# A change to a kernel

A Trainium2 kernel in Tile. Each change is traced through the code before it is run; then its result is given, and at the end why.

## The inputs

From the reference program:

~~~python
D_MODEL = 2048
BATCH = 1
SEQ = 256
DEPTH = 1
GRID_W = 64
CTX_LEN = 256
HEAD_DIM = 128
N_HEADS = D_MODEL // HEAD_DIM
N_KV_HEADS = N_HEADS // 4
WINDOW = 128
BLOCK = 128
C_CONV = D_MODEL
CONV_K = 31
FFN_HIDDEN = -(-8 * D_MODEL // (3 * 256)) * 256
ROPE_BASE = 10000.0
ALPHA = (2.0 * DEPTH) ** 0.25
BETA = (8.0 * DEPTH) ** -0.25
EPS = 1e-6
NEG_INF = -1e30
Q_COLS = N_HEADS * HEAD_DIM
KV_COLS = N_KV_HEADS * HEAD_DIM
OFF_K = Q_COLS
OFF_V = OFF_K + KV_COLS
OFF_GLU = OFF_V + KV_COLS
OFF_GATE = OFF_GLU + 2 * C_CONV
IN_COLS = OFF_GATE + 2 * D_MODEL
kernel_name = 'hybrid_gqa_conformer_dit_layer'
_first_inputs = setup_inputs
_narrow_inputs = setup_inputs
~~~

The reference program's inputs, by name, type and shape:

~~~text
x: float32 [1, 256, 2048]
c: float32 [1, 2048]
ctx: float32 [1, 256, 2048]
c_ctx: float32 [2048]
w_mod: float32 [1, 2048, 12288]
b_mod: float32 [1, 12288]
w_in: float32 [1, 2048, 11264]
attn_sink: float32 [1, 16]
conv_w: float32 [1, 31, 2048]
conv_b: float32 [1, 2048]
conv_norm_g: float32 [1, 2048]
conv_norm_b: float32 [1, 2048]
w_attn_proj: float32 [1, 2048, 2048]
w_conv_proj: float32 [1, 2048, 2048]
w_out: float32 [1, 2048, 2048]
ln1_g: float32 [1, 2048]
ln1_b: float32 [1, 2048]
w_ffn_in: float32 [1, 2048, 11264]
w_ffn_out: float32 [1, 5632, 2048]
ln2_g: float32 [1, 2048]
ln2_b: float32 [1, 2048]
~~~

## The kernel

This version passes the check below. Parts that the changes do not touch are left out, as marked.

~~~python
from contextlib import ExitStack
import numpy as np
import concourse.bass as bass
import concourse.tile as tile
from concourse import mybir
from concourse._compat import with_exitstack
F32 = mybir.dt.float32
F32R = mybir.dt.float32r
AF = mybir.ActivationFunctionType
OP = mybir.AluOpType
AX = mybir.AxisListType
ET = mybir.EngineType
PSUM = bass.MemoryType.PSUM
P = 128
SEQ = 256
D = 2048
KT = D // P
H = 16
HKV = 4
G = H // HKV
DH = 128
NK = 512
FF = 5632
NF = FF // P
TAPS = 31
PAD = TAPS // 2
GRID_W = 64
ALPHA = 2.0 ** 0.25
EPS = 1e-6
NEG = -1e30
SCALE = DH ** -0.5
OFF_K = H * DH
OFF_V = OFF_K + HKV * DH
OFF_A = OFF_V + HKV * DH
OFF_GT = OFF_A + D
OFF_GA = OFF_GT + D
OFF_GC = OFF_GA + D
# ... lines 38 to 45 stand in the diff
    c = np.zeros((P, 1028), np.float32)
    c[:, 0:128] = np.eye(P, dtype=np.float32)
    t = np.arange(SEQ)
    n = DH // 4
    inv = (np.float32(10000.0) ** (-np.arange(n, dtype=np.float32) / np.float32(n))).astype(np.float32)
    pos = np.stack([t // GRID_W, t % GRID_W], 1).astype(np.float32)
    ang = pos[:, :, None] * inv
# ... lines 53 to 68 left out
def layer(ctx, tc, x, c, cx, c_ctx, w_mod, b_mod, w_in, attn_sink, conv_w, conv_b, conv_norm_g, conv_norm_b,
          w_attn_proj, w_conv_proj, w_out, ln1_g, ln1_b, w_ffn_in, w_ffn_out, ln2_g, ln2_b, consts, out):
    nc = tc.nc
    pe, act, dve, sp = nc.tensor, nc.scalar, nc.vector, nc.sync
    cp = ctx.enter_context(tc.tile_pool(name="cp", bufs=1))
    sb = ctx.enter_context(tc.tile_pool(name="sb", bufs=1))
    pp = ctx.enter_context(tc.tile_pool(name="pp", bufs=1, space=PSUM))
    ctx.enter_context(tc.manual_schedule(engines={ET.PE, ET.SP}))
    def t16(shape, name, dt=F32):
        return sb.tile(shape, dt, name=name, tag="t16", bufs=7)
    def t8(shape, name, dt=F32):
        return sb.tile(shape, dt, name=name, tag="t8", bufs=2)
    def sg(name, shape=(P, 512), dt=F32):
        return sb.tile(list(shape), dt, name=name, tag="sg", bufs=6)
    def small(n, name):
        return sb.tile([P, n], F32, name=name, tag="small" + name, bufs=2)
    def mm(name):
        return pp.tile([P, 512], F32, name=name, tag="mm", bufs=4)
    def aux(name):
        return pp.tile([P, 512], F32, name=name, tag="aux", bufs=2)
    def big(name):
        return pp.tile([P, 2, 512], F32, name=name, tag="big", bufs=1)
    flip = [0, True]
    def copy(o, i):
        flip[0] ^= 1
        if flip[0] or not flip[1]:
            act.activation(o, i, AF.Copy)
        else:
            dve.tensor_copy(o, i)
    def hi_lo(hi, lo, src):
        act.activation(hi, src, AF.Copy)
        dve.tensor_sub(lo, src, hi.bitcast(F32))
    cst = cp.tile([P, 1028], F32, name="cst")
    ident = cst[:, 0:128]
    ones = cst[:, 896:1024]
    sel = cst[:, 1024:1026]
# ... lines 105 to 125 left out
    vT = cp.tile([P, 112], F32, name="vT")
    cwT = cp.tile([P, 496], F32, name="cwT")
    csil = cp.tile([P, KT, 32], F32, name="csil")
    ones_d = cp.tile([P, P], F32, name="ones_d")
    shv = cp.tile([P, KT, 2], F32, name="shv")
    scv = cp.tile([P, KT, 2], F32, name="scv")
    mvx = cp.tile([P, 2, 2], F32, name="mvx")
    rsx = cp.tile([P, 2], F32, name="rsx")
    mvc = cp.tile([P, 2, 2], F32, name="mvc")
    rsc = cp.tile([P, 2], F32, name="rsc")
    mod2 = cp.tile([P, 2, KT], F32, name="mod2")
    AB = cp.tile([P, 2, KT], F32, name="AB")
    conv_bT, cn_gT, cn_bT, ln1_gT, ln1_bT = (vT[:, 32 + 16 * i:48 + 16 * i] for i in range(5))
    def rstd(r, var, tmp):
        dve.tensor_scalar(tmp[0], var, EPS, None, op0=OP.add)
# ... lines 141 to 145 left out
    def row_stats(xt, mv, r, name):
        st = sb.tile([P, 2, 4, 6], F32, name="st" + name, tag="st", bufs=2)
        for t in range(2):
            for q in range(4):
                dve.bn_stats(st[:, t, q, :], xt[:, t, 512 * q:512 * (q + 1)])
            dve.bn_aggr(mv[:, t, :], st[:, t])
        tm = small(4, "rs")
        rstd(r, mv[:, :, 1], (tm[:, 0:2], tm[:, 2:4]))
    units = []
    done = {}
    class Unit:
        pass
    def unit(kind, src, work, post=None, shape=(P, 4, 512)):
        u = Unit()
        u.kind, u.src, u.work, u.post, u.shape = kind, src, work, post, list(shape)
        u.after, u.keep = [], False
        units.append(u)
        return u
    def wsrc(w, k0, c0, nk=4, ncol=512):
        return w[k0 * P:(k0 + nk) * P, c0:c0 + ncol].rearrange("(k p) n -> p k n", p=P)
    def emit_load(u, i):
        if u.kind == "call":
            u.src()
            return
        u.raw = sb.tile(u.shape, F32, name=f"raw{i}", tag="raw", bufs=LOADS)
        sp.dma_start(u.raw, u.src)
    def emit_split(u, i):
        if u.kind != "w":
            return
        nk, nc_ = u.shape[1:]
        h = max(1, nk // 2)
        u.hi, u.lo = [], []
        if u.keep:
            t = t16([P, 2, nk, nc_], f"hl{i}", F32R)
        for a in range(0, nk, h):
            if u.keep:
                hi, lo = t[:, 0, a:a + h], t[:, 1, a:a + h]
            else:
                hi = sb.tile([P, h, nc_], F32R, name=f"hi{i}_{a}", tag="whi", bufs=2 * SPLITS)
                lo = sb.tile([P, h, nc_], F32R, name=f"lo{i}_{a}", tag="wlo", bufs=2 * SPLITS)
            with tc.high_priority(offset=URGENT):
# ... lines 187 to 206 stand in the diff
            cs = slice(P * ct, P * ct + P)
            o = ps[ct // 2][:, 256 * (ct % 2):256 * (ct % 2) + 256]
            if True:
                k = k0 + ki
                l = last and ki == 3
                pe.matmul(o, u.hi[ki][:, cs], xh[:, k, :], start=first and ki == 0 and ct % 2 == 0, stop=False,
# ... lines 213 to 219 stand in the diff
            def work(u, q=q):
                if q == 0:
                    st["ps"] = [mm(f"{name}{i}") for i in range(2)]
                if not late:
                    mul(st["ps"], x2[0], x2[1], 4 * q, u, q == 0, q == 3)
                    return
                held.append(u)
                mul([st["ps"][0]], x2[0], x2[1], 4 * q, u, q == 0, q == 3, (0,))
                if q == 3:
# ... lines 229 to 239 stand in the diff
        def __getitem__(self, i):
            return self.v[i]
    hT, hcT, aT, yT, mT, h2T = (Lazy() for _ in range(6))
    env = {}
    def load_x(src, name):
        xt = t16([P, 2, D], name)
        for t in range(2):
            sp.dma_start(xt[:, t, :], src[P * t:P * t + P, :])
        env[name] = xt
    def norm_x(name, mv, r):
        xt = env[name]
        row_stats(xt, mv, r, name)
        for t in range(2):
            dve.tensor_scalar(xt[:, t, :], xt[:, t, :], mv[:, t, 0:1], r[:, t:t + 1], op0=OP.subtract, op1=OP.mult)
        xT = t16([P, KT, SEQ], name + "T")
        for k2 in range(KT // 2):
            ps = mm(f"{name}t{k2}").rearrange("p (k s) -> p k s", k=2)
            for i in range(2):
                for t in range(2):
                    k = 2 * k2 + i
                    pe.transpose(ps[:, i, P * t:P * t + P], xt[:, t, P * k:P * k + P], ident)
            copy(xT[:, 2 * k2:2 * k2 + 2, :], ps)
        env[name + "T"] = xT
    def vectors():
        ps = aux("cps")
        pe.transpose(ps[:, 0:32], cc, ident[0:32, 0:32])
        dve.memset(csil, 0.0)
        act.activation(csil[:, :, 0:2], ps[:, 0:32].rearrange("p (s k) -> p k s", s=2), AF.Silu)
    def vectors2():
        ps = mm("vps")
        pe.transpose(ps[:, 0:112], v1[0:112], ident[0:112, 0:112])
        dve.tensor_copy(vT, ps[:, 0:112])
        ps = mm("vps2")
        for i in range(4):
            n = 128 if i < 3 else 112
            pe.transpose(ps[:, P * i:P * i + n], v2[0:n, i, :], ident[0:n, 0:n])
# ... lines 276 to 327 stand in the diff
        cb = rope_c[:, t, :].unsqueeze(1).to_broadcast([P, G, DH])
        dve.tensor_tensor(dv, v, cb, OP.mult)
        t2 = sg("rope")
        pv = ps.rearrange("p (h a f e) -> p h a f e", h=G, a=2, f=2)
        tv = t2.rearrange("p (h a f e) -> p h a f e", h=G, a=2, f=2)
        sv = rope_s[:, t, :].rearrange("p (a f e) -> p a f e", a=2, f=2)
        for f in range(2):
            sbk = sv[:, :, f, :].unsqueeze(1).to_broadcast([P, G, 2, 32])
            dve.tensor_tensor(tv[:, :, :, f, :], pv[:, :, :, 1 - f, :], sbk, OP.mult)
        dve.tensor_add(dst, dst, t2)
    pieces = []
# ... lines 339 to 384 stand in the diff
            for t in range(2):
                ps = aux(f"kt{s}{t}").rearrange("p (h k) -> p h k", h=HKV)
                for h in range(HKV):
                    pe.transpose(ps[:, h, :], src[:, t, DH * h:DH * h + DH], ident)
                copy(env["kT"][:, :, 256 * s + P * t:256 * s + P * t + P], ps)
    def q_post(j, ps):
        if j == 0:
            s1, s2 = t16([P, 4096], "scr1"), t8([P, 2048], "scr2")
            env["p"] = s1[:, 0:2048].rearrange("p (h k) -> p h k", h=G)
            env["pT"] = s1[:, 2048:4096].rearrange("p (k q) -> p k q", k=4)
            env["qT"] = s2[:, 0:1024].rearrange("p (h s) -> p h s", h=G)
            env["qr"] = s2[:, 1024:2048].rearrange("p (t f) -> p t f", t=2)
            env["at"] = t16([P, H, SEQ], "at")
        for t in range(2):
            rope(env["qr"][:, t, :], ps[t], t)
    def q_transpose():
        for h2 in range(2):
            ps = aux("qt").rearrange("p (h s) -> p h s", h=2)
# ... lines 403 to 407 left out
    def scores(j, b, h2):
        ps = big(f"s{j}{b}{h2}")
# ... lines 410 to 412 left out
        ks = slice(P * (1 - b), P * (1 - b) + P)
# ... lines 414 to 433 left out
    def p_values(j, b):
        ps = aux("pv")
# ... lines 436 to 438 left out
        hs, qs = slice(G * j, G * j + G), slice(P * b, P * b + P)
        copy(env["at"][:, hs, qs], pv)
    def split_attn():
        aT.v = [t16([P, H, SEQ], "ahi", F32R), t16([P, H, SEQ], "alo", F32R)]
        for q in range(4):
            ks = slice(4 * q, 4 * q + 4)
            hi_lo(aT[0][:, ks, :], aT[1][:, ks, :], env["at"][:, ks, :])
    def mod_row(name, c0):
        n = [0]
        def work(u, k):
            if k == 0:
                acc = t8([P, D], name)
                env[name] = acc
# ... lines 452 to 459 stand in the diff
        return make
    def mod_bcast(name):
        acc = dst = env[name]
        for j in range(4):
            ps = aux(name + f"b{j}")
            js = slice(512 * j, 512 * j + 512)
            pe.matmul(ps, ones, acc[:, js], start=True, stop=True)
            act.activation(dst[:, js], ps, AF.Copy)
    def mod_cols(name, dst):
        acc = env[name]
        ps = aux(name + "c")
        for k in range(KT):
            pe.matmul(ps[:, k:k + 1], acc[:, P * k:P * k + P], ones[:, 0:1], start=k == 0, stop=k == KT - 1,
                      skip_group_check=True)
        dve.tensor_copy(dst, ps[:, 0:KT])
    conv_q = []
    def gt_post(j, ps):
        env[f"sg{j}"] = []
        for i in range(2):
            s = sg(f"gt{j}{i}")
            act.activation(s, ps[i], AF.Sigmoid)
            env[f"sg{j}"].append(s)
    def a_post(j, ps):
        if j == 0:
            env["y"] = t16([P, KT, SEQ], "y")
            ub = t16([P, 4096], "ub")
            env["u"] = [ub[:, 1144 * r:1144 * r + 1144].rearrange("p (k s) -> p k s", k=4) for r in range(3)]
            for r in range(3):
                dve.memset(env["u"][r][:, :, 0:PAD], 0.0)
                dve.memset(env["u"][r][:, :, PAD + SEQ:PAD + SEQ + PAD], 0.0)
        u = env["u"][j % 3]
# ... lines 491 to 512 stand in the diff
        for n in (4, 2, 1):
            dve.tensor_add(t[:, 0:n, :], t[:, 0:n, :], t[:, n:2 * n, :])
        env[name] = t
    def col_mean(name):
        ps = aux(name)[:, 0:SEQ]
        pe.matmul(ps, ones_d, env[name][:, 0, :], start=True, stop=True)
        return ps
    def conv_mean():
        y = env["y"]
        m = sg("cm", (P, SEQ))
        dve.tensor_copy(m, col_mean("ysum"))
        env["sq"] = t16([P, KT, SEQ], "sq")
        for q in range(4):
            ys = y[:, 4 * q:4 * q + 4, :]
            dve.tensor_tensor(ys, ys, m.unsqueeze(1).to_broadcast([P, 4, SEQ]), OP.subtract)
            act.activation(env["sq"][:, 4 * q:4 * q + 4, :], ys, AF.Square)
        col_sum(env["sq"], "sqsum")
    def conv_var():
# ... lines 531 to 534 left out
        yT.v = [t16([P, KT, SEQ], "yhi", F32R), t16([P, KT, SEQ], "ylo", F32R)]
        for q in range(4):
            ks = slice(4 * q, 4 * q + 4)
# ... lines 538 to 541 left out
    def ap_post(j, ps):
        if j == 0:
            env["m1"] = t16([P, KT, SEQ], "m1")
        for i in range(2):
            ks = slice(4 * j + 2 * i, 4 * j + 2 * i + 2)
            dve.tensor_tensor(env["m1"][:, ks, :].rearrange("p k s -> p (k s)"), ps[i], env[f"sga{j}"][i], OP.mult)
    def gc_post(j, ps):
        if j == 0:
            env["gc"] = t16([P, KT, SEQ], "gc")
        for i in range(2):
            ks = slice(4 * j + 2 * i, 4 * j + 2 * i + 2)
            act.activation(env["gc"][:, ks, :].rearrange("p k s -> p (k s)"), ps[i], AF.Sigmoid)
    def cp_post(j, ps):
        if j == 0:
            mT.v = [t16([P, KT, SEQ], "mhi", F32R), t16([P, KT, SEQ], "mlo", F32R)]
        for i in range(2):
            ks = slice(4 * j + 2 * i, 4 * j + 2 * i + 2)
            g = env["gc"][:, ks, :].rearrange("p k s -> p (k s)")
            m = env["m1"][:, ks, :].rearrange("p k s -> p (k s)")
            dve.tensor_tensor(g, ps[i], g, OP.mult)
            dve.tensor_add(m, m, g)
            hi_lo(mT[0][:, ks, :], mT[1][:, ks, :], env["m1"][:, ks, :])
    def reload_x():
        load_x(x, "z")
    def renorm_x():
        z = env["z"]
        for t in range(2):
            dve.tensor_scalar(z[:, t, :], z[:, t, :], mvx[:, t, 0:1], rsx[:, t:t + 1], op0=OP.subtract, op1=OP.mult)
    def residual(z, js, ps, g, t, st, q):
        tmp = sg(f"res{t}")
        dve.tensor_tensor(tmp, ps, g[:, js], OP.mult)
        dve.scalar_tensor_tensor(z[:, t, js], z[:, t, js], ALPHA, tmp, OP.mult, OP.add)
        dve.bn_stats(st[:, t, q, :], z[:, t, js])
    def wo_post(j, ps, t=None):
# ... lines 576 to 585 stand in the diff
        rstd(r, mv[:, 1:2], (tm[:, 0:1], tm[:, 1:2]))
        return mv, r
    def ln1(t):
        z = env["z"]
# ... lines 590 to 621 stand in the diff
        dve.tensor_add(AB[:, 1, :], AB[:, 1, :], mod2[:, 0, :])
    def bcast_rows(a, b, name):
        t = t16([P, 2, D], name)
        for i, s in enumerate((a, b)):
            act.dma_start(t[:, i, :], bass.AP(tensor=s.tensor, offset=s.offset, ap=[[0, P], [1, D]]))
        env[name] = t
    def x_new(t):
        z, l = env["z"], env["ln1"]
        dve.tensor_tensor(z[:, t, :], z[:, t, :], l[:, 0, :], OP.mult)
        dve.tensor_tensor(z[:, t, :], z[:, t, :], l[:, 1, :], OP.add)
    def hidden(k):
        return env["hid"][k // KT][:, k % KT, :]
    def fg_post(j, ps):
        if j == 0:
            env["hid"] = [t16([P, KT, SEQ], f"hid{i}") for i in range(3)]
        env[f"sgf{j}"] = []
        for i in range(2):
            s = sg(f"fg{j}{i}")
            act.activation(s, ps[i], AF.Silu)
            env[f"sgf{j}"].append(s)
    def fu_post(j, ps):
        for i in range(2):
            k = 4 * j + 2 * i
            o = env["hid"][k // KT][:, k % KT:k % KT + 2, :].rearrange("p k s -> p (k s)")
            dve.tensor_tensor(o, ps[i], env[f"sgf{j}"][i], OP.mult)
    def ffn_out_unit(hf, q):
        nq = NF // 2
        first, last, late = q == 0, q == nq - 1, hf == 1 and q >= nq - LATE
        k = 2 * q
        def work(u):
            if first:
                if hf == 0:
                    env["fo0"] = [[mm(f"fo0{t}{j}") for j in range(2)] for t in range(2)]
                else:
                    b = big("fo1")
                    env["fo1"] = [[b[:, 0, :], b[:, 1, :]], [aux("fo10"), aux("fo11")]]
            fo = env[f"fo{hf}"]
            if late:
                if q == nq - LATE:
                    env["hr"] = t16([P, 2, 2 * LATE, SEQ], "hrl", F32R)
                    env["held"] = []
                i = 2 * (q - nq + LATE)
                hr = [env["hr"][:, s, i:i + 2, :] for s in range(2)]
            else:
# ... lines 666 to 679 stand in the diff
        return u
    def fo_res(hf, t, j):
        if "st2" not in env:
            env["st2"] = sb.tile([P, 2, 4, 6], F32, name="st2", tag="st", bufs=2)
        jj = 2 * hf + j
# ... lines 685 to 692 stand in the diff
            dve.scalar_tensor_tensor(z[:, t, hs], z[:, t, hs], mv[:, 0:1], l[:, 0, hs], OP.subtract, OP.mult)
            dve.scalar_tensor_tensor(z[:, t, hs], z[:, t, hs], r, l[:, 1, hs], OP.mult, OP.add)
            sp.dma_start(out[P * t:P * t + P, hs], z[:, t, hs])
    rows_make = {n: mod_row(n, D * i) for n, i in (("g1", 2), ("sh2", 3), ("sc2", 4), ("g2", 5))}
    rows_left = [(n, k) for n in ("g1", "sh2", "sc2", "g2") for k in range(KT)]
    due = [0, 0, None]
    def sc2_done():
        mod_cols("sc2", mod2[:, 1, :])
# ... lines 701 to 708 stand in the diff
                units[-1].after.append(rows_done[due[2]])
            return
        if due[0] >= 100 and rows_left:
            due[0] -= 100
            n, k = rows_left.pop(0)
            rows_make[n](k)
            if k == KT - 1:
                due[1], due[2] = ROW_GAP, n
    def call(f):
# ... lines 718 to 777 stand in the diff
    glu[0].after.append(kv_finish)
    seq = qs + glu[24:] + pairs
    todo = [[] for _ in range(32)]
    for j in range(4):
        for b in range(2):
            e = 4 * j + 2 * b + 5
            todo[e + 4].append((0, p_values, (j, b)))
            for h2 in range(2):
                todo[e + h2].append((2, scores, (j, b, h2)))
                todo[e + h2 + 2].append((1, p_transpose, (h2,)))
        todo[4 * j + 4].append((3, q_transpose, ()))
    for u, t in zip(seq, todo):
# ... lines 790 to 801 stand in the diff
    ffn[16].after.append(lambda: x_new(0))
    ffn[18].after.append(lambda: x_new(1))
# ... lines 804 to 814 stand in the diff
            split += 1
        u.work(u)
        if u.post:
            u.post()
        for f in u.after:
            f()
_INS = ['x', 'c', 'ctx', 'c_ctx', 'w_mod', 'b_mod', 'w_in', 'attn_sink', 'conv_w', 'conv_b', 'conv_norm_g',
        'conv_norm_b', 'w_attn_proj', 'w_conv_proj', 'w_out', 'ln1_g', 'ln1_b', 'w_ffn_in', 'w_ffn_out', 'ln2_g',
        'ln2_b']
_OUT = (SEQ, D)
def kernel(**inputs):
# ... lines 826 to 829 left out
    for name in _INS:
# ... lines 831 to 833 left out
        args.append(nc.dram_tensor(f"in_{name}_dram", a.shape, F32, kind="ExternalInput").ap())
    arrays["consts_dram"] = constants()
    args.append(nc.dram_tensor("consts_dram", arrays["consts_dram"].shape, F32, kind="ExternalInput").ap())
    args.append(nc.dram_tensor("out_0_dram", _OUT, F32, kind="ExternalOutput").ap())
# ... lines 838 to 841 left out
~~~

## The check

Each version is built for the chip and then run in the instruction-level simulator with its race detector on. The run must end, and the outputs must be finite and agree with the reference within bounds. A version can fail by a data race, a semaphore race, a deadlock, NaN or inf, wrong values, a read of memory that it has not written, or a refusal by the build. The simulator fills memory that was never written with NaN and refuses most reads of bytes that still belong to an earlier tile. Tile gives a tile its slot at its first write; tiles of one tag take their slots in the order in which the code first writes them, while other ready work may be reordered; a deadlock over slots is found when the kernel is built. The race detector takes semaphore waits and drains, with what follows from them, as order. Queue order serves between TensorE's matmuls and transposes, except in the row-tile case below; on another engine it does not order a compute instruction's write after an earlier compute instruction's read, whatever the distance. It also counts as data races, when nothing orders them, two engines on one PSUM bank and 32-partition quadrant, reads included; two matmuls from different row tiles of one tiling mode into one bank and quadrant; and two Pool instructions in which different Q7 cores both read or both write the same 16 partitions, the cores being counted from each operand's start partition. A wait on an engine's compute instruction covers its earlier compute instructions. Most reads of SBUF or PSUM bytes last written under another tensor's name are refused, padding included.

## Change 1, to the kernel above

~~~diff
--- before.py
+++ after.py
@@ -38,8 +38,7 @@
 LOADS = 3
 SPLITS = 2
 URGENT = 2000
-BACK = 300
-GROUPS = (2, 2, 4, 4, 2, 2)
+CONV_RATE = 155
 LATE = 3
 ROW_GAP = 3
 def constants():
@@ -187,20 +186,18 @@
                 hi_lo(hi, lo, u.raw[:, a:a + h])
             u.hi += [hi[:, k] for k in range(h)]
             u.lo += [lo[:, k] for k in range(h)]
-    def mm_as(ps, xh, xl, k0, u, first, last, toks=(0, 1), nk=4, nj=1):
+    def mm_as(ps, xh, xl, k0, u, first, last, toks=(0, 1), nk=4, cols=None):
         for ki in range(nk):
             for i, t in enumerate(toks):
                 ts = slice(P * t, P * t + P)
                 a, b = xh[:, k0 + ki, ts], xl[:, k0 + ki, ts]
                 f, l = first and ki == 0, last and ki == nk - 1
-                for j in range(nj):
-                    js = slice(512 * j, 512 * j + 512)
-                    o = ps[i][j] if nj > 1 else ps[i]
+                outs = [(ps[i], slice(0, 512))] if cols is None else \
+                    [(ps[i][n], slice(512 * j, 512 * j + 512)) for n, j in enumerate(cols)]
+                for o, js in outs:
                     pe.matmul(o, a, u.hi[ki][:, js], start=f, stop=False, skip_group_check=True)
                     pe.matmul(o, a, u.lo[ki][:, js], start=False, stop=False, skip_group_check=True)
-                for j in range(nj):
-                    js = slice(512 * j, 512 * j + 512)
-                    o = ps[i][j] if nj > 1 else ps[i]
+                for o, js in outs:
                     pe.matmul(o, b, u.hi[ki][:, js], start=False, stop=l, skip_group_check=True)
     def mm_ws(ps, xh, xl, k0, u, first, last):
         for ct, ki in [(ct, ki) for a in (0, 2) for ct in range(4) for ki in (a, a + 1)]:
@@ -213,7 +210,7 @@
                           skip_group_check=True)
                 pe.matmul(o, u.hi[ki][:, cs], xl[:, k, :], start=False, stop=False, skip_group_check=True)
                 pe.matmul(o, u.lo[ki][:, cs], xh[:, k, :], start=False, stop=l, skip_group_check=True)
-    def chunk(lst, mul, w, c0, x2, post, name, num=0, den=1, late=False):
+    def chunk(lst, mul, w, c0, x2, post, name, rate=0, late=False):
         st = {}
         held = []
         for q in range(4):
@@ -229,11 +226,13 @@
                     post(st["ps"], 0)
                     for i, v in enumerate(held):
                         mul([st["ps"][1]], x2[0], x2[1], 4 * i, v, i == 0, i == 3, (1,))
+                        if i >= 2:
+                            ln1_rest(0, (2 * i - 4, 2 * i - 3))
                     post(st["ps"], 1)
             u = unit("w", wsrc(w, 4 * q, c0), work, (lambda: post(st["ps"])) if q == 3 and not late else None)
             u.keep = late and q < 2
             lst.append(u)
-            add_rows(num, den)
+            add_rows(rate)
     class Lazy:
         def __init__(self):
             self.v = [None, None]
@@ -276,52 +275,58 @@
         dve.tensor_copy(cwT, ps[:, 0:496])
         dve.tensor_scalar(nsink, sink, -1.0, None, op0=OP.mult)
         dve.tensor_scalar(ones_d, ones, 1.0 / D, None, op0=OP.mult)
-    def mod_head(k0, n, kind):
+    def mod_head(k0, kind):
         st = {}
         c0 = (0, D)[kind] + P * k0
-        nk = 16 // n
-        nu = KT // nk
+        def load(q):
+            if q == 0:
+                st["w"] = t16([P, KT, 2 * P], f"wm{k0}{kind}")
+            sp.dma_start(st["w"][:, 8 * q:8 * q + 8, :], wsrc(w_mod, 8 * q, c0, 8, 2 * P))
         def evac():
-            st["a"] = sg(f"moda{k0}{kind}", (P, n * P))
-            act.activation(st["a"], st["ps"][:, 0:n * P], AF.Copy)
+            st["a"] = sg(f"moda{k0}{kind}", (P, 2 * P))
+            act.activation(st["a"], st["ps"][:, 0:2 * P], AF.Copy)
         def reduce():
             ps = aux(f"modr{k0}{kind}")
-            for i in range(n):
-                pe.matmul(ps[:, 2 * i:2 * i + 2], st["a"][:, P * i:P * i + P], sel, start=i == 0, stop=i == n - 1,
+            for i in range(2):
+                pe.matmul(ps[:, 2 * i:2 * i + 2], st["a"][:, P * i:P * i + P], sel, start=i == 0, stop=i == 1,
                           skip_group_check=True)
-            ks = slice(k0, k0 + n)
-            bm = vT[:, 16 * kind + k0:16 * kind + k0 + n].unsqueeze(2).to_broadcast([P, n, 2])
-            r = ps[:, 0:2 * n].rearrange("p (k s) -> p k s", s=2)
+            ks = slice(k0, k0 + 2)
+            bm = vT[:, 16 * kind + k0:16 * kind + k0 + 2].unsqueeze(2).to_broadcast([P, 2, 2])
+            r = ps[:, 0:4].rearrange("p (k s) -> p k s", s=2)
             if kind == 0:
                 dve.tensor_tensor(shv[:, ks, :], r, bm, OP.add)
             else:
                 dve.scalar_tensor_tensor(scv[:, ks, :], r, 1.0, bm, OP.add, OP.add)
         us = []
-        for q in range(nu):
+        for q in range(2):
             def work(u, q=q):
                 if q == 0:
                     st["ps"] = aux(f"mod{k0}{kind}")
-                for i in range(nk):
+                for i in range(8):
                     j = i % 4
-                    pe.matmul(st["ps"][32 * j:32 * j + 32, 0:n * P], csil[:, nk * q + i, :], u.raw[:, i, :],
-                              start=q == 0 and i < 4, stop=q == nu - 1 and i >= nk - 4, skip_group_check=True,
+                    pe.matmul(st["ps"][32 * j:32 * j + 32, 0:2 * P], csil[:, 8 * q + i, :], st["w"][:, 8 * q + i, :],
+                              start=q == 0 and i < 4, stop=q == 1 and i >= 4, skip_group_check=True,
                               tile_position=(0, 32 * j))
-            us.append(unit("f", wsrc(w_mod, nk * q, c0, nk, n * P), work, evac if q == nu - 1 else None,
-                           shape=(P, nk, n * P)))
+            us.append(unit("call", lambda q=q: load(q), work, evac if q == 1 else None))
         return us, reduce
-    def modulate(k0, n):
-        for s, (src, dst) in enumerate((("x", hT), ("ctx", hcT))):
-            if k0 == 0:
-                dst.v = [t16([P, KT, SEQ], f"h{s}hi", F32R), t16([P, KT, SEQ], f"h{s}lo", F32R)]
+    def modulate(k0):
+        if k0 == 0:
+            hT.v = [t16([P, KT, SEQ], f"hhi", F32R), t16([P, KT, SEQ], f"hlo", F32R)]
+        ks = slice(k0, k0 + 2)
+        for s, src in enumerate(("x", "ctx")):
+            if s == 0:
+                hi, lo = hT[0][:, ks, :], hT[1][:, ks, :]
+            else:
+                if k0 == 0:
+                    env["hc"] = t8([P, 2, 2, 2, SEQ], "hc", F32R)
+                hi, lo = (env["hc"][:, k0 // 2 % 2, i] for i in range(2))
             xT = env[src + "T"]
-            for k2 in range(k0, k0 + n, 2):
-                tmp = sg(f"hm{s}{k2}", (P, 2, SEQ))
-                for i in range(2):
-                    k = k2 + i
-                    dve.tensor_scalar(tmp[:, i, :], xT[:, k, :], scv[:, k, s:s + 1], shv[:, k, s:s + 1],
-                                      op0=OP.mult, op1=OP.add)
-                ks = slice(k2, k2 + 2)
-                hi_lo(dst[0][:, ks, :], dst[1][:, ks, :], tmp)
+            tmp = sg(f"hm{s}{k0}", (P, 2, SEQ))
+            for i in range(2):
+                k = k0 + i
+                dve.tensor_scalar(tmp[:, i, :], xT[:, k, :], scv[:, k, s:s + 1], shv[:, k, s:s + 1],
+                                  op0=OP.mult, op1=OP.add)
+            hi_lo(hi, lo, tmp)
     def rope(dst, ps, t):
         v = ps.rearrange("p (h d) -> p h d", h=G)
         dv = dst.rearrange("p (h d) -> p h d", h=G)
@@ -339,46 +344,50 @@
     def run_pieces(n):
         for _ in range(min(n, len(pieces))):
             pieces.pop(0)()
-    def kv_unit(k0, n, kind):
-        st = {}
-        def piece(u, i, s):
-            k = k0 + i
-            if s == 0:
-                if k == 0:
-                    env[f"kv{kind}"] = [mm(f"kv{kind}{t}") for t in range(2)]
-                ps, x2, f, l = env[f"kv{kind}"], hT, k == 0, k == KT - 1
+    def kv_piece(u, k0, i, kind, s):
+        k = k0 + i
+        if s == 0:
+            if k == 0:
+                env[f"kv{kind}"] = [mm(f"kv{kind}{t}") for t in range(2)]
+            ps, f, l = env[f"kv{kind}"], k == 0, k == KT - 1
+            hi, lo = hT[0][:, k, :], hT[1][:, k, :]
+        else:
+            if i == 0:
+                b = env["kvb"] = big(f"kvc{k0}{kind}")
+            b = env["kvb"]
+            ps, f, l = [b[:, 0, :], b[:, 1, :]], i == 0, i == 1
+            hi, lo = (env["hc"][:, k0 // 2 % 2, z, i, :] for z in range(2))
+        cs = slice(512 * kind, 512 * kind + 512)
+        for t in range(2):
+            ts = slice(P * t, P * t + P)
+            pe.matmul(ps[t], hi[:, ts], u.hi[i][:, cs], start=f, stop=False, skip_group_check=True)
+            pe.matmul(ps[t], hi[:, ts], u.lo[i][:, cs], start=False, stop=False, skip_group_check=True)
+            pe.matmul(ps[t], lo[:, ts], u.hi[i][:, cs], start=False, stop=l, skip_group_check=True)
+        if s == 1 and i == 1:
+            if k0 == 0 and kind == 0:
+                env["kx"] = t8([P, 2, 2, 512], "kx")
+                kv = t16([P, 4096], "kvt")
+                env["kT"] = kv[:, 0:2048].rearrange("p (h k) -> p h k", h=HKV)
+                env["v"] = kv[:, 2048:4096].rearrange("p (k f) -> p k f", k=4)
+            dst = env["kx"][:, 1] if kind == 0 else env["v"][:, 2:4, :]
+            if k0 == 0:
+                copy(dst, b)
             else:
-                if i == 0:
-                    st["b"] = big(f"kvc{k0}{kind}")
-                ps, x2, f, l = [st["b"][:, 0, :], st["b"][:, 1, :]], hcT, i == 0, i == n - 1
-            for t in range(2):
-                ts = slice(P * t, P * t + P)
-                pe.matmul(ps[t], x2[0][:, k, ts], u.hi[i][:, :], start=f, stop=False, skip_group_check=True)
-                pe.matmul(ps[t], x2[0][:, k, ts], u.lo[i][:, :], start=False, stop=False, skip_group_check=True)
-                pe.matmul(ps[t], x2[1][:, k, ts], u.hi[i][:, :], start=False, stop=l, skip_group_check=True)
-            if s == 1 and i == n - 1:
-                if k0 == 0 and kind == 0:
-                    env["kc"] = t8([P, 2, 512], "kc")
-                    kv = t16([P, 4096], "kvt")
-                    env["kT"] = kv[:, 0:2048].rearrange("p (h k) -> p h k", h=HKV)
-                    env["v"] = kv[:, 2048:4096].rearrange("p (k f) -> p k f", k=4)
-                dst = env["kc"] if kind == 0 else env["v"][:, 2:4, :]
-                if k0 == 0:
-                    copy(dst, st["b"])
-                else:
-                    dve.tensor_add(dst, st["b"], dst)
+                dve.tensor_add(dst, b, dst)
+    def kv_unit(k0):
+        order = ((0, 0), (1, 0), (0, 1), (1, 1)) if k0 == 0 else ((0, 0), (0, 1), (1, 0), (1, 1))
         def work(u):
-            for s in range(2):
-                for i in range(n):
-                    pieces.append(lambda i=i, s=s: piece(u, i, s))
-        return unit("w", wsrc(w_in, k0, (OFF_K, OFF_V)[kind], n), work, shape=(P, n, 512))
+            for kind, s in order:
+                for i in range(2):
+                    pieces.append(lambda kind=kind, s=s, i=i: kv_piece(u, k0, i, kind, s))
+        return unit("w", wsrc(w_in, k0, OFF_K, 2, 1024), work, shape=(P, 2, 1024))
     def kv_rope():
-        kr = t8([P, 2, 512], "kr")
+        kr = env["kr"] = env["kx"][:, 0]
+        env["kc"] = env["kx"][:, 1]
         for t in range(2):
             act.activation(env["v"][:, t, :], env["kv1"][t], AF.Copy)
         for t in range(2):
             rope(kr[:, t, :], env["kv0"][t], t)
-        env["kr"] = kr
     def kv_finish():
         flip[1] = False
         for s, src in enumerate((env["kr"], env["kc"])):
@@ -452,8 +461,7 @@
                 dve.memset(acc, 0.0)
                 act.dma_start(acc[0:1, :], b_mod[:, c0:c0 + D])
             acc = env[name]
-            with tc.high_priority(offset=-BACK):
-                dve.scalar_tensor_tensor(acc, u.raw.rearrange("p a b -> p (a b)"), csil[:, k, 0:1], acc, OP.mult, OP.add)
+            dve.scalar_tensor_tensor(acc, u.raw.rearrange("p a b -> p (a b)"), csil[:, k, 0:1], acc, OP.mult, OP.add)
         def make(k):
             return unit("m", w_mod[k * P:(k + 1) * P, c0:c0 + D].rearrange("p (a b) -> p a b", a=4),
                         lambda u: work(u, k))
@@ -491,22 +499,31 @@
         for i in range(2):
             dve.tensor_tensor(u[:, 2 * i:2 * i + 2, PAD:PAD + SEQ], ps[i].rearrange("p (k s) -> p k s", k=2),
                               env[f"sg{j}"][i].rearrange("p (k s) -> p k s", k=2), OP.mult)
-        y = env["y"]
         for tap in range(TAPS):
+            conv_q.append((j, tap))
+    def conv_group(j, tap, on_act):
+        y, u, k0 = env["y"], env["u"][j % 3], 4 * j
+        ws = [cwT[:, KT * tap + k0 + ct:KT * tap + k0 + ct + 1] for ct in range(4)]
+        if on_act and tap:
+            b = big(f"cv{j}{tap}").rearrange("p a (b s) -> p (a b) s", b=2)
             for ct in range(4):
-                def op(tap=tap, ct=ct):
-                    k = 4 * j + ct
-                    src = u[:, ct, tap:tap + SEQ]
-                    w = cwT[:, KT * tap + k:KT * tap + k + 1]
-                    if tap == 0:
-                        dve.tensor_scalar(y[:, k, :], src, w, conv_bT[:, k:k + 1], op0=OP.mult, op1=OP.add)
-                    else:
-                        dve.scalar_tensor_tensor(y[:, k, :], src, w, y[:, k, :], OP.mult, OP.add)
-                conv_q.append(op)
-    def conv_step(n):
-        for _ in range(min(n, len(conv_q))):
-            with tc.high_priority(offset=-BACK):
-                conv_q.pop(0)()
+                act.activation(b[:, ct, :], u[:, ct, tap:tap + SEQ], AF.Copy, scale=ws[ct])
+            dve.tensor_add(y[:, k0:k0 + 4, :], b, y[:, k0:k0 + 4, :])
+            return
+        for ct in range(4):
+            k = k0 + ct
+            src = u[:, ct, tap:tap + SEQ]
+            if tap == 0:
+                dve.tensor_scalar(y[:, k, :], src, ws[ct], conv_bT[:, k:k + 1], op0=OP.mult, op1=OP.add)
+            else:
+                dve.scalar_tensor_tensor(y[:, k, :], src, ws[ct], y[:, k, :], OP.mult, OP.add)
+    conv_n = [0, 0]
+    def conv_step(n, on_act=False):
+        conv_n[0] += n
+        while conv_n[0] >= 100 and conv_q:
+            conv_n[0] -= 100
+            conv_n[1] ^= 1
+            conv_group(*conv_q.pop(0), on_act and conv_n[1])
     def col_sum(src, name):
         t = t16([P, 8, SEQ], name)
         dve.tensor_add(t, src[:, 0:8, :], src[:, 8:16, :])
@@ -576,10 +593,13 @@
         if j == 0:
             env["st1"] = sb.tile([P, 2, 4, 6], F32, name="st1", tag="st", bufs=2)
         js = slice(512 * j, 512 * j + 512)
-        for i in range(2) if t is None else (t,):
-            residual(env["z"], js, ps[i], env["g1"], i, env["st1"], j)
-        if t is not None:
-            ln1(t)
+        if t is None:
+            for i in range(2):
+                residual(env["z"], js, ps[i], env["g1"], i, env["st1"], j)
+        else:
+            with tc.high_priority(offset=URGENT):
+                residual(env["z"], js, ps[t], env["g1"], t, env["st1"], j)
+                ln1(t)
     def aggr(st, t):
         mv, r, tm = small(2, "mv"), small(1, "r"), small(2, "rs1")
         dve.bn_aggr(mv, st[:, t])
@@ -590,32 +610,29 @@
         mv, r = aggr(env["st1"], t)
         if t == 0:
             h2T.v = [t16([P, KT, SEQ], "h2hi", F32R), t16([P, KT, SEQ], "h2lo", F32R)]
-        ts = slice(P * t, P * t + P)
         for q in range(4):
             hs = slice(512 * q, 512 * q + 512)
             dve.tensor_scalar(z[:, t, hs], z[:, t, hs], mv[:, 0:1], r, op0=OP.subtract, op1=OP.mult)
-        def rest():
-            for q in range(4):
-                ps = aux(f"n{t}{q}").rearrange("p (k s) -> p k s", k=4)
-                tmp = sg(f"h2_{t}{q}", (P, 4, P))
-                for i in range(4):
-                    k = 4 * q + i
-                    pe.transpose(ps[:, i, :], z[:, t, P * k:P * k + P], ident)
-                for i in range(4):
-                    k = 4 * q + i
-                    if i % 2 == 0:
-                        dve.tensor_scalar(tmp[:, i, :], ps[:, i, :], AB[:, 0, k:k + 1], AB[:, 1, k:k + 1],
-                                          op0=OP.mult, op1=OP.add)
-                    else:
-                        act.activation(tmp[:, i, :], ps[:, i, :], AF.Identity, scale=AB[:, 0, k:k + 1],
-                                       bias=AB[:, 1, k:k + 1])
-                ks = slice(4 * q, 4 * q + 4)
-                hi_lo(h2T[0][:, ks, ts], h2T[1][:, ks, ts], tmp)
-        if t == 0:
-            env["ln1_rest"] = rest
-        else:
-            env["ln1_rest"]()
-            rest()
+        if t == 1:
+            ln1_rest(1, range(4))
+    def ln1_rest(t, qs_):
+        z, ts = env["z"], slice(P * t, P * t + P)
+        for q in qs_:
+            ps = aux(f"n{t}{q}").rearrange("p (k s) -> p k s", k=4)
+            tmp = sg(f"h2_{t}{q}", (P, 4, P))
+            for i in range(4):
+                k = 4 * q + i
+                pe.transpose(ps[:, i, :], z[:, t, P * k:P * k + P], ident)
+            for i in range(4):
+                k = 4 * q + i
+                if q % 2 == 0:
+                    dve.tensor_scalar(tmp[:, i, :], ps[:, i, :], AB[:, 0, k:k + 1], AB[:, 1, k:k + 1],
+                                      op0=OP.mult, op1=OP.add)
+                else:
+                    act.activation(tmp[:, i, :], ps[:, i, :], AF.Identity, scale=AB[:, 0, k:k + 1],
+                                   bias=AB[:, 1, k:k + 1])
+            ks = slice(4 * q, 4 * q + 4)
+            hi_lo(h2T[0][:, ks, ts], h2T[1][:, ks, ts], tmp)
     def ab():
         dve.scalar_tensor_tensor(AB[:, 0, :], mod2[:, 1, :], 1.0, ln1_gT, OP.add, OP.mult)
         dve.scalar_tensor_tensor(AB[:, 1, :], mod2[:, 1, :], 1.0, ln1_bT, OP.add, OP.mult)
@@ -666,14 +683,18 @@
                 hr = [sg(f"hr{hf}{q}{i}", (P, 2, SEQ), F32R) for i in range(2)]
             hi_lo(hr[0], hr[1], env["hid"][k // KT][:, k % KT:k % KT + 2, :])
             if not late:
-                mm_as(fo, hr[0], hr[1], 0, u, first, last, nk=2, nj=2)
+                mm_as(fo, hr[0], hr[1], 0, u, first, last, nk=2, cols=(0, 1))
                 return
             env["held"].append((u, hr))
-            mm_as(fo[:1], hr[0], hr[1], 0, u, first, last, (0,), nk=2, nj=2)
+            mm_as(fo[:1], hr[0], hr[1], 0, u, first, last, (0,), nk=2, cols=(0, 1))
             if last:
+                for j in range(2):
+                    fo_res(1, 0, j)
                 ln2(0)
-                for v, h in env["held"]:
-                    mm_as(fo[1:], h[0], h[1], 0, v, False, v is u, (1,), nk=2, nj=2)
+                for j in range(2):
+                    for v, h in env["held"]:
+                        mm_as([[fo[1][j]]], h[0], h[1], 0, v, False, v is u, (1,), nk=2, cols=(j,))
+                    fo_res(1, 1, j)
                 ln2(1)
         u = unit("w", wsrc(w_ffn_out, k, 1024 * hf, 2, 1024), work, shape=(P, 2, 1024))
         u.keep = late and q < nq - 2
@@ -685,8 +706,6 @@
         residual(env["z"], slice(512 * jj, 512 * jj + 512), env[f"fo{hf}"][t][j], env["g2"], t, env["st2"], jj)
     def ln2(t):
         z, l = env["z"], env["ln2"]
-        for j in range(2):
-            fo_res(1, t, j)
         mv, r = aggr(env["st2"], t)
         for q in range(4):
             hs = slice(512 * q, 512 * q + 512)
@@ -701,8 +720,8 @@
         ab()
     rows_done = {"g1": lambda: mod_bcast("g1"), "sh2": lambda: mod_cols("sh2", mod2[:, 0, :]), "sc2": sc2_done,
                  "g2": lambda: mod_bcast("g2")}
-    def add_rows(num, den):
-        due[0] += num
+    def add_rows(rate):
+        due[0] += rate
         if due[1]:
             due[1] -= 1
             if due[1] == 0:
@@ -718,60 +737,54 @@
         return unit("call", lambda: None, lambda u: f())
     call(vectors)
     unit("call", lambda: load_x(x, "x"), lambda u: None)
-    k0 = 0
-    for gi, n in enumerate(GROUPS):
-        us0, red0 = mod_head(k0, n, 0)
+    for gi in range(KT // 2):
+        us, red0 = mod_head(2 * gi, 0)
         if gi == 0:
             call(vectors2)
             call(lambda: norm_x("x", mvx, rsx))
-            unit("call", lambda: load_x(cx, "ctx"), lambda u: None)
-        us1, red1 = mod_head(k0, n, 1)
-        if gi == 0:
-            call(lambda: norm_x("ctx", mvc, rsc))
-        np_ = 4 * GROUPS[gi - 1] - 4 if gi else 0
-        us = us0 + us1
+        us1, red1 = mod_head(2 * gi, 1)
+        us = us + us1
         for i, u in enumerate(us):
-            cnt = np_ * (i + 1) // len(us) - np_ * i // len(us)
-            u.after.append(lambda cnt=cnt: run_pieces(cnt))
+            u.after.append(lambda i=i: run_pieces((2, 2, 1, 1)[i]))
         us1[0].after.append(red0)
-        def end(k0=k0, n=n, red1=red1):
+        def end(gi=gi, red1=red1):
             run_pieces(1)
             red1()
             run_pieces(100)
-            modulate(k0, n)
+            modulate(2 * gi)
+        if gi == 0:
+            unit("call", lambda: load_x(cx, "ctx"), lambda u: norm_x("ctx", mvc, rsc))
         call(end)
-        kv_unit(k0, n, 0)
-        kv_unit(k0, n, 1)
-        k0 += n
+        kv_unit(2 * gi)
     call(lambda: run_pieces(100))
     call(kv_rope)
     glu, qs, pairs, gcu, cpu, wou, ffn, fo = ([] for _ in range(8))
     def glu_chunk(j):
-        chunk(glu, mm_ws, w_in, OFF_GT + 512 * j, hT, lambda ps: gt_post(j, ps), f"gt{j}", 35, 100)
-        chunk(glu, mm_ws, w_in, OFF_A + 512 * j, hT, lambda ps: a_post(j, ps), f"a{j}", 35, 100)
+        chunk(glu, mm_ws, w_in, OFF_GT + 512 * j, hT, lambda ps: gt_post(j, ps), f"gt{j}", 30)
+        chunk(glu, mm_ws, w_in, OFF_A + 512 * j, hT, lambda ps: a_post(j, ps), f"a{j}", 30)
     for j in range(3):
         glu_chunk(j)
     for j in range(4):
-        chunk(qs, mm_as, w_in, 512 * j, hT, lambda ps, j=j: q_post(j, ps), f"q{j}", 35, 100)
+        chunk(qs, mm_as, w_in, 512 * j, hT, lambda ps, j=j: q_post(j, ps), f"q{j}", 30)
     glu_chunk(3)
     def ga(j):
-        chunk(pairs, mm_ws, w_in, OFF_GA + 512 * j, hT, lambda ps: gt_post(f"a{j}", ps), f"ga{j}", 35, 100)
+        chunk(pairs, mm_ws, w_in, OFF_GA + 512 * j, hT, lambda ps: gt_post(f"a{j}", ps), f"ga{j}", 30)
     def ap(j):
-        chunk(pairs, mm_ws, w_attn_proj, 512 * j, aT, lambda ps: ap_post(j, ps), f"ap{j}", 35, 100)
+        chunk(pairs, mm_ws, w_attn_proj, 512 * j, aT, lambda ps: ap_post(j, ps), f"ap{j}", 30)
     for f, j in ((ga, 0), (ap, 0), (ga, 1), (ap, 1), (ga, 2), (ap, 2), (ga, 3), (ap, 3)):
         f(j)
     for j in range(4):
-        chunk(gcu, mm_ws, w_in, OFF_GC + 512 * j, hT, lambda ps, j=j: gc_post(j, ps), f"gc{j}", 35, 100)
+        chunk(gcu, mm_ws, w_in, OFF_GC + 512 * j, hT, lambda ps, j=j: gc_post(j, ps), f"gc{j}", 50)
     for j in range(4):
-        chunk(cpu, mm_ws, w_conv_proj, 512 * j, yT, lambda ps, j=j: cp_post(j, ps), f"cp{j}", 45, 100)
+        chunk(cpu, mm_ws, w_conv_proj, 512 * j, yT, lambda ps, j=j: cp_post(j, ps), f"cp{j}", 60)
     unit("call", lambda: load_x(x, "z"), lambda u: renorm_x())
     for j in range(4):
-        chunk(wou, mm_as, w_out, 512 * j, mT, lambda ps, t=None, j=j: wo_post(j, ps, t), f"wo{j}", 60 if j < 3 else 0, 100,
+        chunk(wou, mm_as, w_out, 512 * j, mT, lambda ps, t=None, j=j: wo_post(j, ps, t), f"wo{j}", 60 if j < 3 else 0,
               late=j == 3)
     assert rows_left[0] == ("g2", 0) and due[1] == 0, (rows_left[0], due)
     for j in range(11):
-        chunk(ffn, mm_ws, w_ffn_in, 512 * j, h2T, lambda ps, j=j: fg_post(j, ps), f"fg{j}", 25, 100)
-        chunk(ffn, mm_ws, w_ffn_in, FF + 512 * j, h2T, lambda ps, j=j: fu_post(j, ps), f"fu{j}", 25, 100)
+        chunk(ffn, mm_ws, w_ffn_in, 512 * j, h2T, lambda ps, j=j: fg_post(j, ps), f"fg{j}", 25 if j else 0)
+        chunk(ffn, mm_ws, w_ffn_in, FF + 512 * j, h2T, lambda ps, j=j: fu_post(j, ps), f"fu{j}", 25 if j else 0)
     for hf in range(2):
         for q in range(NF // 2):
             fo.append(ffn_out_unit(hf, q))
@@ -790,12 +803,12 @@
         for _, f, a in sorted(t, key=lambda x: x[0]):
             u.after.append(lambda f=f, a=a: f(*a))
     seq[23].after.append(split_attn)
-    conv_slots = (glu[:24] + qs + glu[24:] + pairs)[8:]
-    per = -(-4 * 4 * TAPS // len(conv_slots))
-    for u in conv_slots:
-        u.after.append(lambda: conv_step(per))
-    gcu[0].after.append(lambda: conv_step(1000))
-    gcu[1].after.append(lambda: col_sum(env["y"], "ysum"))
+    conv_slots = [(u, True) for u in glu[8:24]] + [(u, False) for u in qs + glu[24:]] + \
+        [(u, True) for u in pairs + gcu[:1]]
+    for u, a in conv_slots:
+        u.after.append(lambda a=a: conv_step(CONV_RATE, a))
+    gcu[1].after.append(lambda: conv_step(100000))
+    gcu[2].after.append(lambda: col_sum(env["y"], "ysum"))
     gcu[4].after.append(conv_mean)
     gcu[8].after.append(conv_var)
     ffn[8].after.append(lambda: bcast_rows(ln1_g, ln1_b, "ln1"))
@@ -804,11 +817,13 @@
     fo[1].after.append(lambda: bcast_rows(ln2_g, ln2_b, "ln2"))
     for i in range(4):
         fo[NF // 2 + 1 + 2 * i].after.append(lambda i=i: fo_res(0, i // 2, i % 2))
-    loaded = split = 0
+    loaded = split = ahead = 0
     for i, u in enumerate(units):
-        while loaded < len(units) and loaded < i + 1 + LOADS:
+        while loaded < len(units) and (loaded <= i or ahead < LOADS):
             emit_load(units[loaded], loaded)
+            ahead += units[loaded].kind != "call"
             loaded += 1
+        ahead -= u.kind != "call"
         split = max(split, i)
         while split < len(units) and split < min(loaded, i + SPLITS):
             emit_split(units[split], split)
~~~

### Trace

1. Hunks in order.
- Constants: `BACK` and `GROUPS` go, `CONV_RATE = 155` comes.
- `mm_as`: `nj` becomes `cols`.
- `chunk`: single `rate`; the late path calls `ln1_rest(0, ...)`.
- `mod_head`: weights move from tag `raw` to a `t16` tile `wm`, loaded by "call" units; `aux` banks.
- `modulate`: the ctx hi/lo pair moves from two `t16` tiles to `hc` (`t8`).
- `kv_piece`/`kv_unit`: one unit of shape (P,2,1024); `kx` (`t8`); `big`, `mm`.
- `kv_rope`: `kr`, `kc` are views of `kx`.
- `mod_row`: priority wrapper removed.
- `conv_group`/`conv_step`: ScalarE writes `big`, VectorE adds.
- `wo_post`, `ln1`, `ln1_rest`: evacuation engine chosen by `q % 2`, not `i % 2`.
- `ffn_out_unit`, `ln2`: `fo_res` moved.
- Schedule: new rates, unit order, conv slots, `ahead` counter.

2. Shapes. `wm` is 16·256·4 = 16 KiB, `hc` is 2·2·2·256·4 = 8 KiB, `kx` is 2·2·512·4 = 8 KiB; all equal their tags' sizes. `raw` (P,2,1024) is 8 KiB. With `nk=2`, `h=1`, hi/lo are [P,1,1024], 4 KiB as before. No growth in SBUF or PSUM.

3. Load loop by hand. Units: 0 vectors, 1 load x, 2–3 wm(0,0), 4 vectors2, 5 norm_x, 6–7 wm(0,1), 8 ctx, 9 end0, 10 kv0. Each later group has four calls, end, kv: kv1=16, kv2=22, kv3=28. At i=0 the loop runs until `ahead` = 3, so it loads units 0–22. That emits x, wm00, wm01, ctx, wm10, wm11, wm20, wm21 as `t16` tiles: eight tiles on `bufs=7`, all first written by `sp.dma_start` before any work is traced. `ahead` falls only at a non-call unit, so the next batch (wm30, wm31, kv3) is traced at i=11.

4. Does the eighth tile block forever? wm21 needs one release. wm00 is read only by the matmuls of units 2–3, which need `csil` (from `vectors`, using `aux`) and `aux("mod00")`; neither needs `t16`. So wm00 frees and wm21 is written. The passing version kept these weights in `raw`, so this pressure on `t16` is new.

5. Next `t16` first writes in code order: xT (unit 5), ctxT (unit 8), hhi, hlo (unit 9). PE is in `manual_schedule`, and its traced order is mod00 matmuls, vectors2, x transposes, mod01 (with red0), ctx transposes, red1, then mod10.
- After wm21: live are x, wm01, ctx, wm10, wm11, wm20, wm21, seven of seven.
- xT is first written by `copy(xT[:, 2 * k2:2 * k2 + 2, :], ps)` and needs a free slot.
- Can x free? Its readers are the transposes of eight `mm` tiles, `bufs=4`. The fifth `mm` tile needs the first one copied into xT, which has no slot. So x stays live.
- Can wm01 free? Its matmuls (units 6–7) stand on PE after all x transposes, and those stall at the fifth tile.
- ctx, wm10, wm11, wm20 and wm21 are read later still on PE.
No slot can be released: xT waits for a slot, the slot waits for mod01 matmuls, these wait behind the x transposes, and those wait for the copy into xT.

6. Does another order break the cycle? Tiles of one tag are first written in code order, so xT cannot take wm00's slot ahead of wm21. Suppose PE could run mod01 early: wm01 frees and xT is written, then x frees and ctxT is written, then ctx frees and hhi is written. Live are then xT, ctxT, hhi, wm10, wm11, wm20, wm21. hlo needs wm10 freed, meaning mod10 (units 11–12) would run on PE ahead of its place; it follows only red1 on PE, and hlo is written by VectorE. Check: mod10 needs `aux`, freed by `evac` and `reduce`, whose VectorE add into `scv` precedes modulate. So mod10 can run and that later point is open. The cycle rests on the xT point alone, and on PE keeping traced order under `manual_schedule`.

7. Recount of step 5, since one slot decides. Lines 105–125 are left out and could only add tiles. The loop condition is `loaded <= i or ahead < LOADS` with `LOADS = 3`; `ahead` rises at units 10, 16 and 22. Group 1 is units 11–14 (wm10, wm11), 15 end, 16 kv1; group 2 is 17–20 (wm20, wm21), 21 end, 22 kv2. `load(q)` allocates at `q == 0`, and `emit_load` calls `u.src()` at once for "call" units. `add_rows` is not called in this phase. Six `wm` tiles plus x and ctx make eight, confirmed. With xT as the ninth, two releases are needed, and only wm00 is readable ahead of the x transposes. The Trainium skill, page TensorE: Matmul & The Clock Gate, states that matmuls stay in program order, so the chip cannot pull mod01 ahead once emitted so.

8. Remaining places, briefly.
- Pieces: eight per kv unit, run 2,2,1,1,1 and the rest in `end` before `modulate`. `hc[:, k0 // 2 % 2]` alternates and is written by `modulate(k0)` before kv_unit(k0)'s pieces read it.
- For k0=0 the order reaches (0,1) before (1,1), so `env["v"]` exists when used. `kx[:, 1]` is copied before it is added to; `kx[:, 0]` is written by `rope` before `kv_finish`.
- `t8`: `hc` and `kx` fill both slots; g1's accumulator follows after the last piece releases `hc`.
- `conv_group`: ScalarE writes fp32 to PSUM, and `dve.tensor_add` has one PSUM input and reads all of `b` after the four writes. Tap 0 takes the VectorE path through `on_act and tap`.
- Conv rate: group 0 is queued at glu[7], groups 1 and 2 at glu[15], glu[23]. `u[0]` is rewritten at glu[31]; 155 per unit over 16 units drains 24 groups, and the 16 `qs` units another 25, so the 31 taps of j=0 are traced before.
- `ln1_rest(0, (0,1))` and `(2,3)` cover q=0–3 after `post(st["ps"], 0)`. One engine per `aux` bank now evacuates.
- `fo_res(1, 1, j)` follows all held matmuls of column j, with `cols=(j,)` giving slice 512j into `fo[1][j]`.
- Row count for the assert: units of rate 30 number 24+16+8+32 = 80 (2400), gc 800, cp 960, wo 720: 4880, enough for 48 rows; gap units only delay. Whether `due[1] == 0` at that point was not run out in full, so the assert stays a lesser risk.

9. Weighing. The assert would be met first but the budget matches 48 rows. The slot cycle on `t16` at xT's first write follows from the printed loop and PE's manual order, independent of timing, and should be found at build. It would vanish at that write if PE's work were reordered so that mod01 ran first. Forecast: a deadlock over slots.

Verdict before the run: it deadlocks (chance of passing: 22 in 100).

### Result

The version deadlocked.

~~~text
DeadlockException: Deadlock detected!
Tile xt4_206 (needed by I-207, InstMatmult from kernel.py::259) is waiting for a slot of tag 'mm' of pool 'pp' (bufs=4); all of that tag's slots are held by xt0_182, xt1_188, xt2_194, xt3_200.
Tile xT_181 (needed by I-187, InstActivation from kernel.py::94) is waiting for a slot of tag 't16' of pool 'sb' (bufs=7); all of that tag's slots are held by ctx_106, wm01_103, wm20_111, wm21_114, wm40_119, wm41_122, x_97.
Tile hi22_0_565 (needed by I-567, InstActivation from kernel.py::98) is waiting for a slot of tag 'whi' of pool 'sb' (bufs=4); all of that tag's slots are held by hi10_0_322, hi10_1_326, hi16_0_441, hi16_1_445.
If the tiles on a line above must be live at the same time, raise bufs= for their tag or give some of them another tag.
  line 853, in kernel: with tile.TileContext(nc) as tc:
~~~

## Trying a fix

Step 5 found this: xT_181 waits in `t16` behind x, ctx, wm01 and its four later weights (named wm20 to wm41 by first column block), and xt4_206 waits in `mm`; hi22_0_565 follows. A repair must make `wm` loads count in `ahead`.

~~~diff
--- before.py
+++ after.py
@@ -164,5 +164,5 @@
         return w[k0 * P:(k0 + nk) * P, c0:c0 + ncol].rearrange("(k p) n -> p k n", p=P)
     def emit_load(u, i):
-        if u.kind == "call":
+        if u.kind in ("call", "f"):
             u.src()
             return
@@ -308,5 +308,5 @@
                               start=q == 0 and i < 4, stop=q == 1 and i >= 4, skip_group_check=True,
                               tile_position=(0, 32 * j))
-            us.append(unit("call", lambda q=q: load(q), work, evac if q == 1 else None))
+            us.append(unit("f", lambda q=q: load(q), work, evac if q == 1 else None))
         return us, reduce
     def modulate(k0):
~~~

First writes in `t16` become x, wm00, wm01, ctx, xT, wm20, ctxT: seven fit. hhi, hlo, wm21 and wm40 then take the slots of x, wm00, wm01 and ctx. kvt takes wm20's and wm41 takes wm21's. Later groups hold five lasting tiles and two weights. The row assert was already passed, since tracing reached the exit. A later slot fault or race that this deadlock hid is the remaining risk. Chance of passing: 77 in 100.

The patched version passed the check.

The run confirms that the two kind edits remove the deadlock, with no second fault behind it; the patched version was not run on a chip. They cure the fault and give up the weight loads issued far ahead. "A repair must make `wm` loads count in `ahead`" is too strong: by the printed loop `LOADS = 2` would stop the first trip at unit 16, with six `t16` tiles before xT. That was not run.

## Why change 1 failed

The check's rule decides it: tiles of one tag are first written in code order, so every weight tile loaded ahead of xT takes its slot first, and xT needs a release that TensorE's order can still reach. Before the change these weights went through tag `raw`, and the loop's bound `loaded < i + 1 + LOADS` counted every unit, calls included.

On a chip. The build stops while the instructions are being ordered, so no program exists and nothing reaches a chip.

The trace in hindsight. Steps 3 and 5 decided it and hold: units 0–22 loaded at once, and the cycle through xT, `mm` and x. The trace's wm10, wm11, wm20 and wm21 are the message's wm20, wm21, wm40 and wm41, named by `k0`.

Step 6 is false in "it follows only red1 on PE", in "So mod10 can run and that later point is open" and in "The cycle rests on the xT point alone". Unit 11's `run_pieces` traces two `kv_piece` calls, which read `hT[1]`, before unit 12's matmuls. Unit 12's reads of the trace's wm10 therefore stand on TensorE behind hlo, while hlo waits for that slot, so running mod01 first would not have been enough. The forecast does not depend on it.

The failing run settles the doubt about the assert, which held, since the build reached scheduling. Step 5 rested on TensorE keeping its traced order, without a printed rule for `manual_schedule`; the reported holders agree with that order.

To carry over. When a change moves prefetched loads into a shared pool tag or alters which units a lookahead counter counts, run the first trip of the load loop and count that tag's tiles written before each tile that the early work needs. Compare the count with `bufs` and with the releases reachable in TensorE's order.
